# A change to a kernel

A Trainium2 kernel in Tile for eight cores. Each change is traced through the code before it is run; then its result is given, and at the end why.

## The inputs

From the reference program:

~~~python
D_MODEL = 2048
BATCH = 1
SEQ = 512
DEPTH = 1
HG_HEADS = 8
HG_DK = 128
HG_DV = 128
HG_FDIM = HG_HEADS * HG_DK
HG_WIDTH = HG_HEADS * HG_DV
HG_CHUNK = 64
NSA_HEADS = 16
NSA_KV = 4
NSA_HG = NSA_HEADS // NSA_KV
HEAD_DIM = 128
NSA_WIDTH = NSA_HEADS * HEAD_DIM
NSA_KVW = NSA_KV * HEAD_DIM
CMP_LEN = 32
CMP_STRIDE = 16
CMP_HIDDEN = 512
SEL_LEN = 64
SEL_TOPK = 16
WINDOW = 512
Q_BLOCK = 128
ROPE_THETA = 500000.0
ROT_DIM = HEAD_DIM // 4
EPS = 1e-6
IN_SPLITS = (HG_FDIM, HG_FDIM, HG_WIDTH, HG_WIDTH,
             NSA_WIDTH,
             NSA_KVW, NSA_KVW, NSA_KVW, NSA_KVW, NSA_KVW, NSA_KVW,
             3 * NSA_HEADS, NSA_WIDTH,
             2 * D_MODEL)
IN_COLS = sum(IN_SPLITS)
kernel_name = "hgrn2_nsa_gated_hybrid"
_first_inputs = setup_float32
_narrow_inputs = setup_float32
~~~

The reference program's inputs, by name, type and shape, before any split over the cores:

~~~text
x: bfloat16 [1, 512, 2048]
norm_w: bfloat16 [1, 2048]
w_in: bfloat16 [1, 2048, 15408]
hg_lb_logits: bfloat16 [2, 1024]
hg_norm_w: bfloat16 [1, 128]
cmp_k_pos: bfloat16 [1, 32, 128]
cmp_k_w1: bfloat16 [1, 4096, 512]
cmp_k_b1: bfloat16 [1, 512]
cmp_k_w2: bfloat16 [1, 512, 128]
cmp_v_pos: bfloat16 [1, 32, 128]
cmp_v_w1: bfloat16 [1, 4096, 512]
cmp_v_b1: bfloat16 [1, 512]
cmp_v_w2: bfloat16 [1, 512, 128]
w_branch_hg: bfloat16 [1, 1024, 2048]
w_branch_nsa: bfloat16 [1, 2048, 2048]
w_out: bfloat16 [1, 2048, 2048]
final_norm_w: bfloat16 [2048]
~~~

## The kernel

This version passes the check below.

~~~python
import numpy as np
from concourse import bass, mybir
BF = mybir.dt.bfloat16
F32 = mybir.dt.float32
ACT = mybir.ActivationFunctionType
ALU = mybir.AluOpType
AX = mybir.AxisListType
ALL8 = ("core_a", "core_b", "hbm")
HG_Q, HG_F, HG_I, HG_Z = 0, 1024, 2048, 3072
NQ, KCMP, KSLC, GATE, NZ, MG = 4096, 6144, 7168, 9216, 9264, 11312
NEG = -1e30
def input_shard_spec():
    return {
        "cmp_k_w1": (None, "hbm", ("core_a", "core_b")),
        "cmp_v_w1": (None, "hbm", ("core_a", "core_b")),
        "w_branch_hg": (None, None, ALL8),
        "w_branch_nsa": (None, None, ALL8),
        "w_out": (None, None, ALL8),
        "final_norm_w": (ALL8,),
    }
def _bf16(a):
    import ml_dtypes
    return np.ascontiguousarray(a, dtype=np.float32).astype(ml_dtypes.bfloat16)
def _bc(ap, dim, n):
    shape = list(ap.shape)
    assert shape[dim] == 1, shape
    shape[dim] = n
    return ap.broadcast_to(shape)
def _consts():
    p = np.arange(128)
    ident = np.eye(128)
    neg = np.where(p[None, :] > p[:, None], NEG, 0.0)
    masks = []
    for h in (1, 2, 4, 8, 16, 32, 64):
        u = np.arange(64)
        t = (u // h) * 2 * h + h + u % h
        masks.append(((p[:, None] // (2 * h)) == (t[None, :] // (2 * h))) & ((p[:, None] // h) % 2 == 0))
    masks = np.concatenate(masks, 1).astype(np.float64)
    cm = np.zeros((128, 4, 32))
    for qt in range(4):
        tt = qt * 128 + p[:, None]
        n = np.arange(32)[None, :]
        cm[:, qt] = (n < 31) & (n * 16 + 31 <= tt)
    cmneg = np.where(cm > 0, 0.0, NEG)
    early = ident
    late = np.concatenate([neg, masks, cmneg.reshape(128, 128), cm.max(2)], 1)
    inv = 500000.0 ** (-np.arange(0, 32, 2) / 32.0)
    ang = np.float32(np.arange(512))[None, :] * np.float32(inv)[:, None]
    c, sn = np.cos(ang), np.sin(ang)
    C, S = np.concatenate([c, c], 0), np.concatenate([-sn, sn], 0)
    keys, plain = np.stack([C, S], 1), np.stack([np.ones_like(C), np.zeros_like(S)], 1)
    rope = np.stack([keys, plain, keys * 128 ** -0.5]).astype(np.float32)
    nat = np.stack([keys, plain]).transpose(0, 3, 2, 1).reshape(2, 4, 128, 2, 32).transpose(0, 2, 3, 1, 4).astype(np.float32)
    return _bf16(early), _bf16(late), rope, np.ascontiguousarray(nat)
def kernel(tc, ins, outs):
    nc = tc.nc
    out = outs[0]
    w_in = ins["w_in"][0].rearrange("(k p) c -> p k c", p=128)
    early_np, late_np, rope_np, nat_np = _consts()
    early_d = nc.inline_tensor(early_np, name="c_early")
    late_d = nc.inline_tensor(late_np, name="c_late")
    rope_d = nc.inline_tensor(rope_np, name="c_rope")
    nat_d = nc.inline_tensor(nat_np, name="c_nat")
    SCALE = 128 ** -0.5
    from contextlib import ExitStack
    with ExitStack() as es:
        cp = es.enter_context(tc.sbuf_pool(name="cp", bufs=1))
        wk = es.enter_context(tc.sbuf_pool(name="wk", bufs=2))
        pm = es.enter_context(tc.psum_pool(name="pm", bufs=3))
        pq = es.enter_context(tc.psum_pool(name="pq", bufs=2))
        pt = es.enter_context(tc.psum_pool(name="pt", bufs=2))
        po = es.enter_context(tc.psum_pool(name="po", bufs=1))
        def T(shape, dt, name, tag=None, bufs=None):
            return cp.tile(shape, dt, name=name, tag=tag or name, bufs=bufs)
        def W(shape, dt, name, tag, bufs):
            return wk.tile(shape, dt, name=name, tag=tag, bufs=bufs)
        def fA(shape, name):
            return W(shape, F32, name, "fA", 3)
        xnT = [T([128, 4, 512], BF, f"xnT{c}", f"rx{c}") for c in range(4)]
        rsr = T([1, 2, 8, 64], BF, "rsr")
        cmpb = T([128, 10, 512], BF, "cmpb", "rc0")
        kvr = T([128, 8, 512], BF, "kvr", "rkva")
        kvs = T([128, 8, 512], BF, "kvs", "rkvb")
        hidr = T([128, 8, 2, 32], F32, "hidr")
        oga = T([128, 8, 512], BF, "oga")
        DEP = mybir.DependencyInfo(mybir.DependencyClass.Sync, mybir.DependencyReason.DATA)
        NOSYNC = mybir.DependencyInfo(mybir.DependencyClass.NoSync, mybir.DependencyReason.DATA)
        loads = []
        gate = []
        def after(inst, on):
            tc.add_manual_dep(inst.ins, on.ins.name, DEP, reason="load order")
        def D(out, in_):
            i = nc.sync.dma_start(out=out, in_=in_)
            if len(loads) >= 3:
                after(i, loads[-3])
            for g in gate:
                after(i, g)
            gate.clear()
            loads.append(i)
            return i
        D0 = nc.sync.dma_start
        D1 = nc.scalar.dma_start
        early = T([128, 128], BF, "early")
        nw16 = T([16, 128], BF, "nw16")
        ident = early[:, 0:128]
        xs = [T([128, 2048], BF, "xs0", "xs"), T([128, 2048], BF, "xs1", "xsn")]
        xs += [W([128, 2048], BF, f"xs{i}", "ot", 2) for i in (2, 3)]
        def xload(c):
            D0(out=xs[c][:].rearrange("p (t d) -> p t d", t=4),
               in_=ins["x"][0].rearrange("(t p) d -> p t d", p=128)[:, :, c * 512:(c + 1) * 512])
        xload(0)
        D0(out=early[:], in_=early_d[:, :])
        D1(out=nw16[:], in_=ins["norm_w"].rearrange("o (k p) -> (o k) p", p=128))
        pid_a = nc.scalar.partition_id()
        pid = nc.sync.partition_id()
        x64 = T([128, 1024], BF, "x64", "og2")
        D1(out=x64[:], in_=ins["x"][0, bass.ds(pid_a * 64, 64), :].rearrange("t (h d) -> (t h) d", h=2))
        pid_t = nc.tensor.partition_id()
        pid_v = nc.vector.partition_id()
        w_sw = T([128, 16, 256], BF, "w_sw", "wb", 3)
        for c in range(4):
            if c:
                xload(c)
            D0(out=w_sw[:, 4 * c:4 * c + 4, :], in_=w_in[:, 4 * c:4 * c + 4, bass.ds(pid * 256 + KSLC, 256)])
        vec = T([43, 128], BF, "vec")
        half = pid % 2
        def wload(name, pieces, split=2):
            n = sum(b for _, b in pieces)
            t = T([128, 16, n], BF, name, "ws" if n < 200 else "wb", 4 if n < 200 else 3)
            step = 16 // split
            for i in range(split):
                o = 0
                for base, width in pieces:
                    D(out=t[:, i * step:(i + 1) * step, o:o + width],
                      in_=w_in[:, i * step:(i + 1) * step, bass.ds(base, width)])
                    o += width
            return t
        mhalf = T([128, 1], F32, "mhalf")
        nc.gpsimd.memset(mhalf[:], -0.5)
        def rsqrt(dst, src, scale, shape):
            tmp = fA(list(shape), "rs_tmp")
            nc.vector.tensor_scalar(out=tmp[:], in0=src, scalar1=scale, scalar2=1e-6, op0=ALU.mult, op1=ALU.add)
            nc.gpsimd.tensor_tensor(out=dst, in0=tmp[:], in1=mhalf[0:shape[0], :].broadcast_to(list(shape)), op=ALU.pow)
        cst = {}
        def open_cc(bufs, sems):
            if "cm" in cst:
                cst["cm"].__exit__(None, None, None)
            cst["cm"] = tc.collective(replica_groups=[list(range(8))], shared_outs=[t[:] for t in bufs], sems=sems)
            cst["cc"] = cst["cm"].__enter__()
            cst["sems"] = iter(cst["cc"].sems)
        open_cc([rsr, cmpb, kvr, hidr, oga], 5)
        def bcast(dst, src, pat, acq=None, **kw):
            s, cc = next(cst["sems"]), cst["cc"]
            if kw.get("a2a"):
                inc = cc.remote_dma_broadcast_einops(dst, src, remote_sem=s, rearrange=pat)
            else:
                inc = cc.remote_dma_broadcast_einops(dst, src, remote_sem=s, repeat=pat)
            cst["trig"] = next(i for i in reversed(nc.cur_bb.bb.instructions) if "RemoteDMABroadcast" in type(i).__name__)
            cc.wait_inc(s, inc, acquire=[acq if acq is not None else dst])
        epst = T([128, 1], F32, "epst")
        nc.gpsimd.memset(epst[:], 1e-6)
        def rstd_act(dst, src, scale, n):
            nc.scalar.activation(dst, src, ACT.Sqrt, bias=epst[0:n, :], scale=scale)
            nc.vector.reciprocal(out=dst, in_=dst)
        zt = T([128, 512], BF, "zt", "og")
        nc.vector.memset(zt[:], 0.0)
        wps = pm.tile([128, 512], F32, name="mm")
        for _ in range(8):
            nc.tensor.matmul(wps[:], zt[:, 0:128], zt[:], start=True, stop=True)
        wact = T([128, 1], F32, "wact")
        nc.scalar.activation(wact[:], zt[:, 0:1], ACT.Tanh)
        onesb = T([128, 128], BF, "onesb")
        nc.gpsimd.memset(onesb[:], 1.0)
        ones1 = onesb[:, 0:1]
        nwp = pt.tile([128, 16], BF, name="tr")
        nc.tensor.transpose(nwp[:], nw16[:], ident[0:16, 0:16])
        nwT = T([128, 16], F32, "nwT")
        nc.vector.tensor_copy(out=nwT[:], in_=nwp[:])
        e64 = T([128, 64], BF, "e64")
        ev = ident.rearrange("p (t h) -> p t h", h=2)
        nc.vector.tensor_tensor(out=e64[:], in0=ev[:, :, 0], in1=ev[:, :, 1], op=ALU.add)
        swps = [pm.tile([128, 512], F32, name="mm") for _ in range(2)]
        def xtrans(c):
            xv = xs[c][:].rearrange("p (t d) -> p t d", t=4)
            for j in range(4):
                k = c * 4 + j
                tp = (pt, pq)[k % 2].tile([128, 4, 128], BF, name=("tr", "sq")[k % 2])
                for tt in range(4):
                    nc.tensor.transpose(tp[:, tt, :], xv[:, tt, j * 128:(j + 1) * 128], ident)
                tv = tp[:].rearrange("p a b -> p (a b)")
                if k % 2:
                    nc.scalar.activation(xnT[c][:, j, :], tv, ACT.Copy, scale=nwT[:, k:k + 1])
                else:
                    nc.vector.tensor_scalar(out=xnT[c][:, j, :], in0=tv, scalar1=nwT[:, k:k + 1], scalar2=None, op0=ALU.mult)
        swp = [t[:].rearrange("p (t c) -> p t c", t=2) for t in swps]
        swl = [None, None]
        def sw_mm(c):
            for k in range(4 * c, 4 * c + 4):
                for tt in range(4):
                    b = tt // 2
                    m = nc.tensor.matmul(swp[b][:, tt % 2, :], xl(k, tt), w_sw[:, k, :], start=(k == 0 and tt % 2 == 0),
                                         stop=(k == 15 and tt % 2 == 1))
                    if swl[b] is not None:
                        tc.add_manual_dep(m.ins, swl[b].ins.name, NOSYNC, reason="one accumulation group of the bank")
                    swl[b] = m
        def xr(k):
            return xnT[k // 4][:, k % 4, :]
        def xl(k, tt):
            return xnT[k // 4][:, k % 4, tt * 128:(tt + 1) * 128]
        xtrans(0)
        ss = T([128, 1], F32, "ss")
        nc.scalar.activation(x64[:], x64[:], ACT.Square, accum_out=ss[:])
        ssh = T([128, 1], BF, "ssh")
        nc.vector.tensor_copy(out=ssh[:], in_=ss[:])
        ssl = T([128, 1], BF, "ssl")
        nc.vector.tensor_tensor(out=ssl[:], in0=ss[:], in1=ssh[:], op=ALU.subtract)
        xtrans(1)
        sw_mm(0)
        rcol = po.tile([64, 1], F32, name="o")
        nc.tensor.matmul(rcol[:], e64[:], ssh[:], start=True, stop=False)
        nc.tensor.matmul(rcol[:], e64[:], ssl[:], start=False, stop=True)
        rsf = T([64, 1], F32, "rsf")
        rsqrt(rsf[:], rcol[:], 1.0 / 2048, [64, 1])
        xtrans(2)
        sw_mm(1)
        rhl = T([64, 2], BF, "rhl")
        nc.vector.tensor_copy(out=rhl[:, 0:1], in_=rsf[:])
        nc.vector.tensor_tensor(out=rhl[:, 1:2], in0=rsf[:], in1=rhl[:, 0:1], op=ALU.subtract)
        rrow = po.tile([1, 2, 64], F32, name="o")
        for a in range(2):
            nc.tensor.matmul(rrow[:, a, :], rhl[:, a:a + 1], ident[0:64, 0:64], start=True, stop=True)
        rss = T([1, 2, 64], BF, "rss")
        nc.vector.tensor_copy(out=rss[:], in_=rrow[:])
        bcast(rsr[:], rss[:], "R p a t -> S p a R t")
        xtrans(3)
        sw_mm(2)
        sw_mm(3)
        ropes = {}
        def rope_load(i, var):
            t = T([32, 2, 512], F32, f"rope{i}")
            D(out=t[:], in_=rope_d[2] if var is None else rope_d[bass.ds(var, 1), :, :, :].squeeze(0))
            ropes[i] = t
        w_f = wload("w_f", [(pid * 128 + HG_F, 128)])
        rnat = T([128, 2, 4, 32], F32, "rnat")
        D(out=rnat[:], in_=nat_d[bass.ds((pid // 2) % 2, 1), :, :, :, :].squeeze(0))
        D0(out=vec[0:1, :], in_=ins["hg_norm_w"][:, :])
        D0(out=vec[1:3, :], in_=ins["hg_lb_logits"][:, bass.ds(pid * 128, 128)])
        D0(out=vec[3:7, :], in_=ins["cmp_k_b1"][0].rearrange("(a b) -> a b", b=128))
        D0(out=vec[7:11, :], in_=ins["cmp_v_b1"][0].rearrange("(a b) -> a b", b=128))
        D0(out=vec[11:27, :], in_=ins["cmp_k_pos"][0, bass.ds(half * 16, 16), :])
        D0(out=vec[27:43, :], in_=ins["cmp_v_pos"][0, bass.ds(half * 16, 16), :])
        w_hq = wload("w_hq", [(pid * 128 + HG_Q, 128)])
        w_cmp = wload("w_cmp", [(pid * 128 + KCMP, 128)])
        rope_load(0, pid // 4)
        w_nq = wload("w_nq", [(pid * 256 + NQ, 256)])
        rope_load(2, None)
        w_v = wload("w_v", [(pid * 128 + HG_I, 128), (pid * 6 + GATE, 6)])
        late = T([128, 708], BF, "late")
        D(out=late[:], in_=late_d[:, :])
        neg = late[:, 0:128]
        masks = late[:, 128:576]
        cmneg = late[:, 576:704].rearrange("p (q n) -> p q n", q=4)
        seen = late[:, 704:708]
        w_hz = wload("w_hz", [(pid * 128 + HG_Z, 128)])
        w1 = []
        def w1load(nm):
            t = T([128, 16, 128], BF, nm + "s", "ws", 4)
            for i in range(2):
                D(out=t[:, 8 * i:8 * i + 8, :], in_=ins[nm][0].rearrange("(l d) h -> d l h", d=128)[:, 8 * i:8 * i + 8, :])
            w1.append(t)
        w1load("cmp_k_w1")
        w_nz = wload("w_nz", [(pid * 256 + NZ, 256)])
        w1load("cmp_v_w1")
        w2 = []
        for nm in ("cmp_k_w2", "cmp_v_w2"):
            t = T([128, 4, 128], BF, nm + "s")
            D(out=t[:], in_=ins[nm][0].rearrange("(q h) d -> h q d", h=128))
            w2.append(t)
        w_m0 = wload("w_m0", [(pid * 256 + MG, 256)])
        w_m1 = wload("w_m1", [(pid * 256 + MG + 2048, 256)])
        wbh = T([128, 8, 256], BF, "wbh", "ws", 4)
        D(out=wbh[:], in_=ins["w_branch_hg"][0].rearrange("(k p) c -> p k c", p=128))
        wbn = T([128, 16, 256], BF, "wbn", "wb", 3)
        D(out=wbn[:], in_=ins["w_branch_nsa"][0].rearrange("(k p) c -> p k c", p=128))
        wo = T([128, 16, 256], BF, "wo", "wb", 3)
        D(out=wo[:], in_=ins["w_out"][0].rearrange("(k p) c -> p k c", p=128))
        xres = T([128, 4, 256], BF, "xres")
        D(out=xres[:], in_=ins["x"][0].rearrange("(t p) c -> p t c", p=128)[:, :, bass.ds(pid * 256, 256)])
        fnw = T([128, 256], BF, "fnw")
        D(out=fnw[:], in_=_bc(ins["final_norm_w"].rearrange("(o c) -> o c", o=1), 0, 128))
        vps = pt.tile([128, 44], BF, name="tr")
        nc.tensor.transpose(vps[:, 0:43], vec[:], ident[0:43, 0:43])
        vT = T([128, 43], F32, "vT")
        nc.scalar.activation(vT[:], vps[:, 0:43], ACT.Copy)
        hgw = T([128, 1], F32, "hgw")
        nc.gpsimd.tensor_scalar(out=hgw[:], in0=vT[:, 0:1], scalar1=0.5, scalar2=None, op0=ALU.mult)
        lbd = T([128, 1], F32, "lbd")
        nc.gpsimd.tensor_sub(out=lbd[:], in0=vT[:, 1:2], in1=vT[:, 2:3])
        lbt = T([128, 1], F32, "lbt")
        nc.scalar.activation(lbt[:], lbd[:], ACT.Tanh, scale=0.5)
        fa = T([128, 1], F32, "fa")
        fb = T([128, 1], F32, "fb")
        nc.gpsimd.tensor_scalar(out=fa[:], in0=lbt[:], scalar1=0.25, scalar2=0.75, op0=ALU.mult, op1=ALU.add)
        nc.gpsimd.tensor_scalar(out=fb[:], in0=lbt[:], scalar1=-0.25, scalar2=0.25, op0=ALU.mult, op1=ALU.add)
        def projT(w, c0, n=128, name="mm", behind=None, at=11):
            ps = pm.tile([128, 512], F32, name=name)
            for k in range(16):
                i = nc.tensor.matmul(ps[0:n, :], w[:, k, c0:c0 + n], xr(k), start=(k == 0), stop=(k == 15))
                if behind and k == at:
                    tc.add_manual_dep(behind.ins, i.ins.name, NOSYNC, reason="its input is late")
            return ps
        def norm(ps):
            t = fA([128, 512], "nrm")
            nc.vector.tensor_tensor(out=t[:], in0=ps[:], in1=rbc[:], op=ALU.mult)
            return t
        def rope_evac(ps, dst, tC, tS, scale):
            ps = norm(ps)
            nc.scalar.activation(dst, ps[:], ACT.Copy, scale=scale)
            t1 = fA([32, 512], "t1")
            nc.gpsimd.tensor_tensor(out=t1[:], in0=ps[0:32, :], in1=tC, op=ALU.mult)
            t2 = fA([32, 512], "t2")
            nc.vector.stream_shuffle(out=t2[:], in_=ps[0:32, :], mask=[(m + 16) % 32 for m in range(32)])
            nc.vector.tensor_tensor(out=t2[:], in0=t2[:], in1=tS, op=ALU.mult)
            nc.vector.tensor_tensor(out=dst[0:32], in0=t1[:], in1=t2[:], op=ALU.add)
        rps = pq.tile([128, 512], F32, name="sq")
        rps3 = rps[:].rearrange("p (r t) -> p r t", r=8)
        for a in range(2):
            rmm = nc.tensor.matmul(rps3, onesb[0:1, :], rsr[:, a], start=(a == 0), stop=(a == 1))
        rbc = T([128, 512], F32, "rbc")
        nc.scalar.activation(rbc[:], rps[:], ACT.Copy)
        rst = T([128, 4], F32, "rst")
        rtp = po.tile([128, 4], F32, name="o")
        for tt in range(4):
            for a in range(2):
                nc.tensor.matmul(rtp[:, tt:tt + 1], rsr[:, a, 2 * tt:2 * tt + 2, :], onesb[0:1, 0:1], start=(a == 0), stop=(a == 1))
        nc.vector.tensor_copy(out=rst[:], in_=rtp[:])
        rsth = T([128, 4], F32, "rsth")
        nc.vector.tensor_scalar(out=rsth[:], in0=rst[:], scalar1=0.5, scalar2=None, op0=ALU.mult)
        z32 = T([128, 4, 2, 32], F32, "z32")
        knv = kvs[:, 0:4:2, :].rearrange("p u (t c) -> p t u c", t=4)
        for tt in range(4):
            v = swp[tt // 2][:, tt % 2, :].rearrange("p (u c) -> p u c", u=2)
            nc.scalar.activation(z32[:, tt], v[:, :, 0:32], ACT.Copy, scale=rst[:, tt:tt + 1])
            nc.scalar.activation(knv[:, tt], v, ACT.Copy, scale=rst[:, tt:tt + 1])
        zr = T([128, 4, 2, 32], F32, "zr")
        zt2 = T([128, 4, 2, 32], F32, "zt2")
        for a in range(2):
            sl, so = slice(16 * a, 16 * a + 16), slice(16 - 16 * a, 32 - 16 * a)
            nc.vector.tensor_tensor(out=zt2[:, :, :, sl], in0=z32[:, :, :, so], in1=_bc(rnat[:, 1, :, sl].unsqueeze(2), 2, 2), op=ALU.mult)
        nc.gpsimd.tensor_tensor(out=zr[:], in0=z32[:], in1=_bc(rnat[:, 0].unsqueeze(2), 2, 2), op=ALU.mult)
        nc.vector.tensor_tensor(out=knv[:, :, :, 0:32], in0=zr[:], in1=zt2[:], op=ALU.add)
        for i in range(2):
            nc.gpsimd.tensor_copy(out=kvs[:, 2 * i + 1, :], in_=kvs[:, 2 * i, :])
            nc.gpsimd.tensor_copy(out=kvs[:, 2 * i + 4:2 * i + 6, :], in_=kvs[:, 2 * i:2 * i + 2, :])
        bcast(kvr[:], kvs[:], "R p S t -> S p R t", a2a=True)
        ps = projT(w_f, 0)
        z = norm(ps)
        th = fA([128, 512], "th")
        nc.scalar.activation(th[:], z[:], ACT.Tanh, scale=0.5)
        HF = T([128, 2064], F32, "HF")
        Fp, Gs, kf, qf = (HF[:, 512 * i:512 * i + 512] for i in range(4))
        nfb = T([128, 1], F32, "nfb")
        nc.vector.tensor_scalar(out=nfb[:], in0=fb[:], scalar1=-1.0, scalar2=None, op0=ALU.mult)
        nc.scalar.activation(Fp[:], th[:], ACT.Identity, scale=fb[:], bias=fa[:])
        nc.scalar.activation(kf[:], th[:], ACT.Identity, scale=nfb[:], bias=fb[:])
        nc.gpsimd.memset(Gs[:], 1.0)
        kbf = T([128, 512], BF, "kbf")
        nc.scalar.activation(kbf[:], kf[:], ACT.Copy)
        ps = projT(w_hq, 0)
        nc.vector.tensor_tensor(out=qf[:], in0=ps[:], in1=rbc[:], op=ALU.mult)
        qbf = T([128, 512], BF, "qbf")
        nc.scalar.activation(qbf[:], qf[:], ACT.Copy)
        QK = []
        QKT = T([128, 9, 512], BF, "QKT")
        h = 1
        for l in range(9):
            t = QKT[:, l, :]
            def vw(a):
                return a[:].rearrange("p (b two h) -> p b two h", two=2, h=h)
            up, lo = vw(t)[:, :, 1, :], vw(t)[:, :, 0, :]
            nc.gpsimd.tensor_tensor(out=up, in0=vw(qf)[:, :, 1, :], in1=vw(Fp)[:, :, 1, :], op=ALU.mult)
            nc.vector.tensor_tensor(out=lo, in0=vw(kf)[:, :, 0, :], in1=vw(Gs)[:, :, 0, :], op=ALU.mult)
            QK.append(t)
            if l < 8:
                nb = 512 // (2 * h)
                fv, gv = vw(Fp), vw(Gs)
                nc.vector.tensor_tensor(out=gv[:, :, 0, :], in0=gv[:, :, 0, :],
                                        in1=_bc(fv[:, :, 1, h - 1:h], 2, h), op=ALU.mult)
                nc.vector.tensor_tensor(out=fv[:, :, 1, :], in0=fv[:, :, 1, :],
                                        in1=_bc(fv[:, :, 0, h - 1:h], 2, h), op=ALU.mult)
            h *= 2
        kcsb = T([128, 512], BF, "kcsb")
        ps = projT(w_cmp, 0)
        rope_evac(ps, kcsb[:], ropes[0][:, 0, :], ropes[0][:, 1, :], 1.0)
        nc.gpsimd.memset(cmpb[:, 0, :], 0.0)
        nc.gpsimd.memset(cmpb[:, 9, :], 0.0)
        bcast(cmpb[:, 1:9, :], kcsb[:], "R p t -> S p R t")
        nq = T([128, 2, 512], BF, "nq")
        for i in range(2):
            ps = projT(w_nq, i * 128)
            rope_evac(ps, nq[:, i, :], ropes[2][:, 0, :], ropes[2][:, 1, :], SCALE)
        hv = T([128, 4, 128], BF, "hv")
        gates = T([128, 4, 6], F32, "gates")
        for e in range(2):
            for o in (0, 16):
                nc.gpsimd.tensor_copy(out=cmpb[:, 9 * e, o:o + 16], in_=vT[:, 11 + 16 * e:27 + 16 * e])
        half_t = pid_t % 2
        hsrc = T([128, 4, 2, 2, 32], F32, "hsrc", "mine")
        for tt in range(4):
            ps = pm.tile([128, 512], F32, name="mm")
            for k in range(16):
                nc.tensor.matmul(ps[:, 0:134], xl(k, tt), w_v[:, k, :], start=(k == 0), stop=(k == 15))
            nc.scalar.activation(hv[:, tt, :], ps[:, 0:128], ACT.Copy, scale=rst[:, tt:tt + 1])
            nc.scalar.activation(gates[:, tt, :], ps[:, 128:134], ACT.Tanh, scale=rsth[:, tt:tt + 1])
        gat = T([128, 4, 6], F32, "gat")
        nc.vector.tensor_scalar(out=gat[:], in0=gates[:], scalar1=1.0, scalar2=None, op0=ALU.add)
        gv0 = T([128, 4, 2], F32, "gv0")
        nc.vector.tensor_tensor(out=gv0[:], in0=gat[:].rearrange("p t (h b) -> p t h b", h=2)[:, :, :, 0],
                                in1=_bc(seen.unsqueeze(2), 2, 2), op=ALU.mult)
        hz = T([128, 512], BF, "hz")
        z = norm(projT(w_hz, 0))
        tz = fA([128, 512], "tz")
        nc.scalar.activation(tz[:], z[:], ACT.Tanh, scale=0.5)
        nc.vector.scalar_tensor_tensor(out=hz[:], in0=tz[:], scalar=1.0, in1=z[:], op0=ALU.add, op1=ALU.mult)
        PX = T([128, 6, 128], BF, "PX")
        ps = pq.tile([128, 512], F32, name="sq")
        pv = ps[:].rearrange("p (l t) -> p l t", l=4)
        nc.tensor.matmul(pv[:, 0, :], QK[7][:, 0:128], QK[7][:, 128:256], start=True, stop=True)
        nc.tensor.matmul(pv[:, 1:3, :], QK[8][:, 0:128], QK[8][:, 256:512], start=True, stop=True)
        nc.scalar.activation(PX[:, 0:3, :], pv[:, 0:3, :], ACT.Copy)
        ps = pq.tile([128, 512], F32, name="sq")
        pv = ps[:].rearrange("p (l t) -> p l t", l=4)
        nc.tensor.matmul(pv[:, 0:2, :], QK[8][:, 128:256], QK[8][:, 256:512], start=True, stop=True)
        nc.tensor.matmul(pv[:, 2, :], QK[7][:, 256:384], QK[7][:, 384:512], start=True, stop=True)
        nc.scalar.activation(PX[:, 3:6, :], pv[:, 0:3, :], ACT.Copy)
        ps = pq.tile([128, 512], F32, name="sq")
        for tt in range(4):
            sl = slice(tt * 128, (tt + 1) * 128)
            nc.tensor.matmul(ps[:, sl], kbf[:, sl], qbf[:, sl], start=True, stop=True)
        PD = T([128, 4, 128], BF, "PD")
        nc.vector.tensor_tensor(out=PD[:], in0=ps[:].rearrange("p (l t) -> p l t", l=4), in1=_bc(ident.unsqueeze(1), 1, 4),
                                op=ALU.mult)
        def upper(a, h):
            return a.rearrange("p (b two h) -> p b two h", two=2, h=h)[:, :, 1, :]
        Ps = []
        for tt in range(4):
            sl = slice(tt * 128, (tt + 1) * 128)
            P = T([128, 448], BF, f"P{tt}")
            ps = pq.tile([128, 512], F32, name="sq")
            for l in range(7):
                nc.tensor.matmul(ps[:, l * 64:(l + 1) * 64], QK[l][:, sl], upper(QK[l][:, sl], 1 << l), start=True, stop=True)
            nc.vector.tensor_tensor(out=P[:], in0=ps[:, 0:448], in1=masks, op=ALU.mult)
            Ps.append(P)
        oh = pm.tile([128, 512], F32, name="mm")
        chain = [nc.tensor.matmul(oh[:, 0:128], hv[:, 0, :], PD[:, 0, :], start=True, stop=False)]
        def pv_mm(*a, **kw):
            i = nc.tensor.matmul(*a, start=False, **kw)
            tc.add_manual_dep(i.ins, chain[-1].ins.name, NOSYNC, reason="one accumulation group of the bank")
            chain.append(i)
        for tt in range(1, 4):
            pv_mm(oh[:, tt * 128:(tt + 1) * 128], hv[:, tt, :], PD[:, tt, :], stop=False)
        pv_mm(oh[:, 128:512], hv[:, 0, :], PX[:, 0:3, :], stop=False)
        pv_mm(oh[:, 256:512], hv[:, 1, :], PX[:, 3:5, :], stop=False)
        pv_mm(oh[:, 384:512], hv[:, 2, :], PX[:, 5, :], stop=False)
        for tt in range(4):
            for l in range(7):
                pv_mm(upper(oh[:, tt * 128:(tt + 1) * 128], 1 << l), hv[:, tt, :], Ps[tt][:, l * 64:(l + 1) * 64],
                      stop=(tt == 3 and l == 6))
        okv = T([128, 4, 512], BF, "okv", "xsn")
        kvv = kvr[:].rearrange("p (kind h) t -> p kind h t", h=2)
        nc.vector.tensor_copy(out=okv[:].unsqueeze(2), in_=kvv[:, :, bass.ds(pid_v // 4, 1), :])
        vnat = [okv[:, 2 * b + 1, :].rearrange("p (t c) -> p t c", t=4) for b in range(2)]
        kT = T([128, 2, 512], BF, "kT")
        for b in range(2):
            tp = pt.tile([128, 4, 128], BF, name="tr")
            for kt in range(4):
                nc.tensor.transpose(tp[:, kt, :], okv[:, 2 * b, kt * 128:(kt + 1) * 128], ident)
            nc.scalar.activation(kT[:, b, :], tp[:].rearrange("p a b -> p (a b)"), ACT.Copy)
        on = [T([128, 2, 256], BF, f"on{i}") for i in range(2)]
        acc = T([128, 4, 256], F32, "acc", "rope0")
        ona = [T([128, 8, 2, 256], BF, f"ona{i}", f"rc{i}") for i in range(2)]
        nz = T([128, 2, 512], BF, "nz", "og2")
        mg = T([128, 4, 512], BF, "mg", "xs")
        mallt = [T([128, 2, 8, 2, 128], BF, f"mall{i}", f"rkv{'ab'[i]}") for i in range(2)]
        fint = [T([128, 2, 8, 129], F32, f"fint{i}", ("QKT", "HF")[i]) for i in range(2)]
        fin = [fint[i // 2][:, i % 2] for i in range(4)]
        mall = [mallt[i // 2][:, i % 2] for i in range(4)]
        plan, now = {}, [0]
        def at(delay, f):
            plan.setdefault(now[0] + delay, []).append(f)
        items = [(hf, hd, j, b) for hf in range(2) for hd in range(2) for j in range(2) for b in range(2)]
        st = [{} for _ in items]
        outp = {}
        def scores(n):
            hf, hd, j, b = items[n]
            qt = 2 * hf + j
            nk = (qt + 1) * 128
            sp = pq.tile([128, 512], F32, name="sq")
            q = nq[:, hd, qt * 128:(qt + 1) * 128]
            nc.tensor.matmul(sp[:, 0:nk], q, kT[:, b, 0:nk], start=True, stop=True)
            st[n].update(s=sp, nk=nk, qt=qt)
        def rowmax(n):
            sp, nk = st[n]["s"], st[n]["nk"]
            nc.vector.tensor_tensor(out=sp[:, nk - 128:nk], in0=sp[:, nk - 128:nk], in1=neg, op=ALU.add)
            m = W([128, 1], F32, "m", "m", 4)
            nc.vector.tensor_reduce(out=m[:], in_=sp[:, 0:nk], axis=AX.X, op=ALU.max, negate=True)
            st[n]["m"] = m
        def expo(n):
            sp, nk = st[n]["s"], st[n]["nk"]
            p = W([128, 512], BF, "p", "p", 3)
            l = W([128, 1], F32, "l", "l", 4)
            nc.scalar.activation(p[:, 0:nk], sp[:, 0:nk], ACT.Exp, bias=st[n]["m"][:], accum_out=l[:])
            st[n].update(p=p, l=l)
        def weights(n):
            hf, hd, j, b = items[n]
            gi = hd * 3 + 1 + b
            r = W([128, 1], F32, "r", "r", 4)
            nc.vector.reciprocal(out=r[:], in_=st[n]["l"][:])
            d = W([128, 128], BF, "dw", "dw", 3)
            nc.gpsimd.tensor_scalar(out=d[:], in0=ident, scalar1=r[:], scalar2=gat[:, st[n]["qt"], gi:gi + 1],
                                    op0=ALU.mult, op1=ALU.mult)
            st[n]["d"] = d
        def flip(n):
            tp = pt.tile([128, 4, 128], F32, name="tr")
            for kt in range(st[n]["qt"] + 1):
                nc.tensor.matmul(tp[:, kt, :], st[n]["p"][:, kt * 128:(kt + 1) * 128], st[n]["d"][:], start=True, stop=True)
            st[n]["tp"] = tp
        def flipped(n):
            k = st[n]["qt"] + 1
            pT = W([128, 4, 128], BF, "pT", "pT", 3)
            nc.scalar.activation(pT[:, 0:k], st[n]["tp"][:, 0:k], ACT.Copy)
            st[n]["pT"] = pT
        def values(n):
            hf, hd, j, b = items[n]
            if (j, b) == (0, 0):
                outp[hf, hd] = po.tile([128, 256], F32, name="o")
            op_ = outp[hf, hd]
            qt = st[n]["qt"]
            for kt in range(qt + 1):
                nc.tensor.matmul(op_[:, j * 128:(j + 1) * 128], vnat[b][:, kt, :], st[n]["pT"][:, kt, :],
                                 start=(b == 0 and kt == 0), stop=(b == 1 and kt == qt))
            if (j, b) == (1, 1):
                nc.scalar.activation(acc[:, 2 * hf + hd, :], op_[:], ACT.Copy)
        def gated(ps, dst):
            tz = fA([128, 512], "tz")
            def first():
                z = norm(ps)
                at(1, lambda: nc.scalar.activation(tz[:], z[:], ACT.Tanh, scale=0.5))
                at(2, lambda: nc.vector.scalar_tensor_tensor(out=dst, in0=tz[:], scalar=1.0, in1=z[:], op0=ALU.add, op1=ALU.mult))
            at(1, first)
        def merge_gate(ps, i):
            def first():
                z = norm(ps)
                at(1, lambda: nc.scalar.activation(mg[:, i, :], z[:], ACT.Tanh, scale=0.5))
            at(2, first)
        def hidden_out(lpv, i):
            g0 = 1 - i
            pc = 0 if i == 0 else 4
            def out():
                for d in range(2):
                    nc.scalar.activation(hsrc[:, :, d, i, 0:31], lpv[:, g0:g0 + 4, :], ACT.Copy)
                    nc.scalar.activation(hsrc[:, :, d, i, 31:32], _bc(lpv[:, pc:pc + 1, 0:1], 1, 4), ACT.Copy)
                if i:
                    bcast(hidr[:], hsrc[:].rearrange("p g d k n -> p (g d) k n"), "R p S k n -> S p R k n", a2a=True)
            at(1, out)
        def filler():
            for u in FILL:
                if u[0] == "n":
                    i = int(u[1])
                    lps = (pt.tile([128, 512], F32, name="tr") if i else po.tile([128, 256], F32, name="o"))
                    lpv = lps[:, 0:155].rearrange("p (g n) -> p g n", g=5)
                    cv = cmpb[:, 5 * i:5 * i + 5, bass.ds(half_t * 16, 496)].rearrange("p g (n i) -> p g n i", i=16)
                    ps = pm.tile([128, 512], F32, name="mm")
                    for k in range(16):
                        nc.tensor.matmul(ps[:], w_nz[:, k, i * 128:(i + 1) * 128], xr(k), start=(k == 0), stop=(k == 15))
                        nc.tensor.matmul(lpv, w1[i][:, k, :], cv[:, :, :, k], start=(k == 0), stop=(k == 15))
                        if k == 15:
                            hidden_out(lpv, i)
                            gated(ps, nz[:, i, :])
                        yield
                else:
                    i = int(u[1])
                    ps = pm.tile([128, 512], F32, name="mm")
                    for k in range(16):
                        nc.tensor.matmul(ps[:], (w_m0, w_m1)[i // 2][:, k, (i % 2) * 128:(i % 2) * 128 + 128], xr(k),
                                         start=(k == 0), stop=(k == 15))
                        if k == 15:
                            merge_gate(ps, i)
                        yield
        fl = filler()
        def fill(n):
            for _ in range(n):
                next(fl, None)
        hg = {}
        def hg0():
            hg["osq"] = T([128, 512], BF, "osq", "PX")
            nc.scalar.activation(hg["osq"][:], oh[:], ACT.Square)
        def hg1():
            ops = pt.tile([128, 4], F32, name="tr")
            for tt in range(4):
                nc.tensor.matmul(ops[:, tt:tt + 1], hg["osq"][:, tt * 128:(tt + 1) * 128], ones1, start=True, stop=True)
            ors = T([128, 4], F32, "ors")
            rsqrt(ors[:], ops[:], 1.0 / 128, [128, 4])
            hg["dg"] = T([128, 4, 128], BF, "dgh", "PD")
            nc.gpsimd.tensor_tensor(out=hg["dg"][:], in0=_bc(ident.unsqueeze(1), 1, 4), in1=_bc(ors[:].unsqueeze(2), 2, 128),
                                    op=ALU.mult)
        def hg2():
            rp = pt.tile([128, 512], F32, name="tr")
            nc.tensor.matmul(rp[:], onesb[:], hg["dg"][:], start=True, stop=True)
            hzr = fA([128, 512], "hzr")
            nc.vector.scalar_tensor_tensor(out=hzr[:], in0=hz[:], scalar=hgw[:], in1=rp[:], op0=ALU.mult, op1=ALU.mult)
            og = T([128, 512], BF, "og")
            nc.vector.tensor_tensor(out=og[:], in0=hzr[:], in1=oh[:], op=ALU.mult)
            bcast(oga[:], og[:], "R p t -> S p R t")
        hr = hidr[:].rearrange("p (q d) k n -> p q d k n", d=2)
        hx = T([128, 4, 2, 32], F32, "hx")
        hx2 = T([128, 4, 2, 32], F32, "hx2")
        hid = T([128, 4, 3, 32], BF, "hid")
        kc = T([128, 32], BF, "kc")
        vc = T([64, 128], BF, "vc")
        sc = T([128, 4, 2, 32], F32, "sc")
        scb = T([128, 4, 2, 32], BF, "scb")
        scT = T([64, 4, 128], BF, "scT")
        cp_ = {}
        def c0():
            pre = T([128, 4, 2, 32], F32, "pre")
            nc.vector.tensor_tensor(out=pre[:], in0=hr[:, :, 0], in1=hr[:, :, 1], op=ALU.add)
            b1 = vT[:, 3:11].rearrange("p (k q) -> p q k", k=2)
            pb = T([128, 4, 2], F32, "pb")
            nc.vector.tensor_tensor(out=pb[:], in0=pre[:, :, :, 31], in1=b1, op=ALU.add)
            nc.vector.tensor_tensor(out=hx[:], in0=pre[:], in1=_bc(pb[:].unsqueeze(3), 3, 32), op=ALU.add)
        def c0s():
            nc.scalar.activation(hx2[:], hx[:], ACT.Square, scale=0.044715 ** 0.5)
        def c0y():
            nc.vector.scalar_tensor_tensor(out=hx2[:], in0=hx2[:], scalar=1.0, in1=hx[:], op0=ALU.add, op1=ALU.mult)
        def c0a():
            nc.scalar.activation(hx2[:], hx2[:], ACT.Tanh, scale=0.7978845608028654)
        def c1():
            nc.vector.scalar_tensor_tensor(out=hid[:, :, 0:2, :], in0=hx2[:], scalar=1.0, in1=hx[:], op0=ALU.add, op1=ALU.mult)
            nc.vector.tensor_copy(out=hid[:, :, 2, :], in_=hid[:, :, 1, :])
        def c2():
            ps = pt.tile([128, 512], F32, name="tr")
            for q in range(4):
                nc.tensor.matmul(ps[:, 0:32], w2[0][:, q, :], hid[:, q, 0, :], start=(q == 0), stop=(q == 3))
            for q in range(4):
                nc.tensor.matmul(ps[0:64, 128:256], hid[:, q, 1:3, :], w2[1][:, q, :], start=(q == 0), stop=(q == 3))
            nc.vector.tensor_scalar(out=kc[:], in0=ps[:, 0:32], scalar1=0.5, scalar2=None, op0=ALU.mult)
            nc.vector.tensor_scalar(out=vc[:], in0=ps[0:64, 128:256], scalar1=0.5, scalar2=None, op0=ALU.mult)
        def c3():
            ps = pt.tile([128, 512], F32, name="tr")
            sv = ps[:, 0:256].rearrange("p (q h n) -> p q h n", q=4, h=2)
            for qt in range(4):
                for hd in range(2):
                    nc.tensor.matmul(sv[:, qt, hd, :], nq[:, hd, qt * 128:(qt + 1) * 128], kc[:], start=True, stop=True)
            nc.vector.tensor_tensor(out=sc[:], in0=sv, in1=_bc(cmneg.unsqueeze(2), 2, 2), op=ALU.add)
            mx = T([128, 4, 2], F32, "mx")
            nc.vector.tensor_reduce(out=mx[:], in_=sc[:], axis=AX.X, op=ALU.max)
            nc.vector.tensor_tensor(out=sc[:], in0=sc[:], in1=_bc(mx[:].unsqueeze(3), 3, 32), op=ALU.subtract)
        def c3a():
            nc.scalar.activation(sc[:], sc[:], ACT.Exp)
        def c4():
            lsum = T([128, 4, 2], F32, "lsum")
            nc.vector.tensor_reduce(out=lsum[:], in_=sc[:], axis=AX.X, op=ALU.add)
            nc.vector.reciprocal(out=lsum[:], in_=lsum[:])
            nc.vector.tensor_tensor(out=lsum[:], in0=lsum[:], in1=gv0[:], op=ALU.mult)
            nc.vector.tensor_tensor(out=scb[:], in0=sc[:], in1=_bc(lsum[:].unsqueeze(3), 3, 32), op=ALU.mult)
        def c5():
            tp = pt.tile([64, 4, 128], BF, name="tr")
            for qt in range(4):
                nc.tensor.transpose(tp[:, qt, :], scb[:, qt], ident)
            nc.vector.tensor_copy(out=scT[:], in_=tp[:])
        def finish(hf):
            for hd in range(2):
                av = acc[:, 2 * hf + hd, :]
                ps = pt.tile([128, 256], F32, name="tr")
                nc.tensor.matmul(ps[:], vc[hd * 32:hd * 32 + 32, :], scT[hd * 32:hd * 32 + 32, 2 * hf:2 * hf + 2, :],
                                 start=True, stop=True)
                nc.vector.tensor_tensor(out=av, in0=ps[:], in1=av, op=ALU.add)
                nc.vector.scalar_tensor_tensor(out=on[hf][:, hd, :], in0=av, scalar=0.25,
                                               in1=nz[:, hd, hf * 256:(hf + 1) * 256], op0=ALU.mult, op1=ALU.mult)
            bcast(ona[hf][:], on[hf][:], "R p j t -> S p R j t")
        N = len(items)
        FILL = ("n0", "n1", "m0", "m1", "m2", "m3")
        STEPS = {-3: [hg0], -1: [hg1], 1: [hg2], 9: [c0], 10: [c0y], 11: [c1], 12: [lambda: open_cc([*ona, *mallt, *fint], 10)], 13: [c3], 14: [c4],
                 16: [lambda: finish(0)], 19: [lambda: finish(1)]}
        PRE = {10: c0s, 11: c0a, 14: c3a}
        AFTER = {12: c2, 15: c5}
        for n, fs in STEPS.items():
            plan.setdefault(n, []).extend(fs)
        with tc.manual_schedule(engines={mybir.EngineType.DVE, mybir.EngineType.Activation, mybir.EngineType.PE,
                                         mybir.EngineType.Pool}):
            for n in range(-3, N + 16):
                now[0] = n
                if 0 <= n - 3 < N:
                    values(n - 3)
                if 0 <= n - 2 < N:
                    flip(n - 2)
                if 0 <= n < N:
                    scores(n)
                if 0 <= n - 2 < N:
                    flipped(n - 2)
                if n in PRE:
                    PRE[n]()
                if 0 <= n - 1 < N:
                    weights(n - 1)
                if 0 <= n < N:
                    rowmax(n)
                    expo(n)
                for f in plan.get(n, ()):
                    f()
                fill(4)
                if n in AFTER:
                    AFTER[n]()
            fill(99)
            for n in range(N + 16, N + 20):
                now[0] = n
                for f in plan.get(n, ()):
                    f()
        m1s = {}
        def branch_hg(tp, hs=(0, 1)):
            ph = pq.tile([128, 2, 2, 128], F32, name="sq")
            for h in hs:
                ts = slice((2 * tp + h) * 128, (2 * tp + h) * 128 + 128)
                for ct in range(2):
                    cs = slice(ct * 128, ct * 128 + 128)
                    for r in range(8):
                        nc.tensor.matmul(ph[:, h, ct, :], wbh[:, r, cs], oga[:, r, ts], start=(r == 0), stop=(r == 7))
            for h in hs:
                tt = 2 * tp + h
                m1s[tt] = W([128, 2, 128], F32, "m1", "m1", 4)
                nc.vector.scalar_tensor_tensor(out=m1s[tt][:], in0=mg[:, 0:2, tt * 128:tt * 128 + 128], scalar=1.0, in1=ph[:, h],
                                               op0=ALU.add, op1=ALU.mult)
        def branch(tt):
            hf, js = tt // 2, slice((tt % 2) * 128, (tt % 2) * 128 + 128)
            ts = slice(tt * 128, tt * 128 + 128)
            pn = pt.tile([128, 2, 128], F32, name="tr")
            m1 = m1s[tt]
            for ct in range(2):
                cs = slice(ct * 128, ct * 128 + 128)
                for r in range(8):
                    for j in range(2):
                        nc.tensor.matmul(pn[:, ct, :], wbn[:, 2 * r + j, cs], ona[hf][:, r, j, js],
                                         start=(r == 0 and j == 0), stop=(r == 7 and j == 1))
            m2 = fA([128, 2, 128], "m2")
            nc.vector.scalar_tensor_tensor(out=m2[:], in0=mg[:, 2:4, ts], scalar=1.0, in1=pn[:], op0=ALU.add, op1=ALU.mult)
            mer = W([128, 2, 128], BF, "mer", "mer", 2)
            nc.vector.tensor_tensor(out=mer[:], in0=m1[:], in1=m2[:], op=ALU.add)
            bcast(mall[tt], mer[:], "R p c t -> S p R c t")
        ots = [W([128, 8, 256], BF, "ot", "ot", 2) for _ in range(2)]
        ots += [T([128, 8, 256], BF, "ot2", "xsn"), T([128, 8, 256], BF, "ot3", "xs")]
        def wout(tt):
            ps = pm.tile([128, 512], F32, name="mm")
            for r in range(8):
                for ct in range(2):
                    nc.tensor.matmul(ps[:, 0:256], mall[tt][:, r, ct, :], wo[:, 2 * r + ct, :],
                                     start=(r == 0 and ct == 0), stop=(r == 7 and ct == 1))
            hres = fA([128, 256], "hres")
            nc.vector.scalar_tensor_tensor(out=hres[:], in0=ps[:, 0:256], scalar=0.5, in1=xres[:, tt, :],
                                           op0=ALU.mult, op1=ALU.add)
            fs = T([128, 129], F32, f"fs{tt}")
            hsq = fA([128, 256], "hsq")
            nc.scalar.activation(hsq[:], hres[:], ACT.Square, accum_out=fs[:, 128:129])
            nc.vector.tensor_tensor(out=fs[:, 0:128].bitcast(BF), in0=hres[:], in1=fnw[:], op=ALU.mult)
            bcast(fin[tt][:], fs[:], "R p c -> S p R c")
        frs = [T([128, 1], F32, f"fr{i}") for i in range(4)]
        def pre(tt):
            st = wk.tile([128, 1], F32, name="st")
            nc.vector.tensor_reduce(out=st[:], in_=fin[tt][:, :, 128], axis=AX.X, op=ALU.add)
            rstd_act(frs[tt][:], st[:], 1.0 / 2048, 128)
        def post(tt):
            ot = ots[tt]
            fv = fin[tt][:].bitcast(BF)
            if tt == 3:
                for a, b, c in ((0, 3, 4), (4, 6, 8)):
                    nc.vector.tensor_scalar(out=ot[:, a:b], in0=fv[:, a:b, 0:256], scalar1=frs[tt][:], scalar2=None, op0=ALU.mult)
                    nc.scalar.activation(ot[:, b:c], fv[:, b:c, 0:256], ACT.Copy, scale=frs[tt][:])
                    nc.sync.dma_start(out=out[0, tt * 128:(tt + 1) * 128, a * 256:c * 256].rearrange("p (r c) -> p r c", c=256),
                                      in_=ot[:, a:c])
                return
            nc.vector.tensor_scalar(out=ot[:, 0:5], in0=fv[:, 0:5, 0:256], scalar1=frs[tt][:], scalar2=None, op0=ALU.mult)
            nc.scalar.activation(ot[:, 5:8], fv[:, 5:8, 0:256], ACT.Copy, scale=frs[tt][:])
            nc.sync.dma_start(out=out[0, tt * 128:(tt + 1) * 128, :].rearrange("p (r c) -> p r c", r=8), in_=ot[:])
        with tc.manual_schedule(engines={mybir.EngineType.DVE, mybir.EngineType.Activation, mybir.EngineType.PE,
                                         mybir.EngineType.Pool}):
            nc.scalar.activation(wact[:], mg[:, 3, 0:1], ACT.Sqrt, bias=epst[:], scale=0.0)
            branch_hg(0, (0,))
            branch(0)
            branch_hg(0, (1,))
            branch(1)
            wout(0)
            branch_hg(1, (0,))
            branch_hg(1, (1,))
            branch(2)
            pre(0)
            post(0)
            branch(3)
            wout(1)
            wout(2)
            pre(1)
            wout(3)
            post(1)
            pre(2)
            post(2)
            pre(3)
            post(3)
        cst["cm"].__exit__(None, None, None)
~~~

## The check

Each version is built for the chip and then run in the instruction-level simulator with its race detector on. The run must end, and the outputs must be finite and agree with the reference within bounds. A version can fail by a data race, a semaphore race, a deadlock, NaN or inf, wrong values, a read of memory that it has not written, or a refusal by the build. The simulator fills memory that was never written with NaN and refuses most reads of bytes that still belong to an earlier tile. Tile gives a tile its slot at its first write; tiles of one tag take their slots in the order in which the code first writes them, while other ready work may be reordered; a deadlock over slots is found when the kernel is built.

## Change 1, to the kernel above

~~~diff
--- before.py
+++ after.py
@@ -670,14 +670,14 @@
                 nc.tensor.transpose(tp[:, qt, :], scb[:, qt], ident)
             nc.vector.tensor_copy(out=scT[:], in_=tp[:])
         def finish(hf):
+            av = acc[:, 2 * hf:2 * hf + 2, :]
+            ps = pt.tile([128, 2, 256], F32, name="tr")
             for hd in range(2):
-                av = acc[:, 2 * hf + hd, :]
-                ps = pt.tile([128, 256], F32, name="tr")
-                nc.tensor.matmul(ps[:], vc[hd * 32:hd * 32 + 32, :], scT[hd * 32:hd * 32 + 32, 2 * hf:2 * hf + 2, :],
+                nc.tensor.matmul(ps[:, hd, :], vc[hd * 32:hd * 32 + 32, :], scT[hd * 32:hd * 32 + 32, 2 * hf:2 * hf + 2, :],
                                  start=True, stop=True)
-                nc.vector.tensor_tensor(out=av, in0=ps[:], in1=av, op=ALU.add)
-                nc.vector.scalar_tensor_tensor(out=on[hf][:, hd, :], in0=av, scalar=0.25,
-                                               in1=nz[:, hd, hf * 256:(hf + 1) * 256], op0=ALU.mult, op1=ALU.mult)
+            nc.vector.tensor_tensor(out=av, in0=ps[:], in1=av, op=ALU.add)
+            nc.vector.scalar_tensor_tensor(out=on[hf][:], in0=av, scalar=0.25, in1=nz[:, :, hf * 256:(hf + 1) * 256],
+                                           op0=ALU.mult, op1=ALU.mult)
             bcast(ona[hf][:], on[hf][:], "R p j t -> S p R j t")
         N = len(items)
         FILL = ("n0", "n1", "m0", "m1", "m2", "m3")
@@ -790,8 +790,8 @@
             wout(0)
             branch_hg(1, (0,))
             branch_hg(1, (1,))
+            pre(0)
             branch(2)
-            pre(0)
             post(0)
             branch(3)
             wout(1)
~~~

### Trace

1. The diff, hunk by hunk.
 - Hunk 1, `finish(hf)`: two `[128, 256]` F32 tiles of tag `tr` in `pt` become one `[128, 2, 256]` F32 tile. The matmuls write `ps[:, hd, :]`. One add and one `scalar_tensor_tensor` cover both heads, over `acc[:, 2*hf:2*hf+2, :]`, `nz[:, :, ...]` and `on[hf][:]`.
 - Hunk 2: `pre(0)` moves from after `branch(2)` to before it. It touches `fin[0]`, `st`, `frs[0]`, and the DVE order.

2. Shapes in hunk 1. `av` is `[128,2,256]` from `acc` `[128,4,256]`: planes 0 and 1 for hf=0, planes 2 and 3 for hf=1. `nz[:, :, 0:256]` or `[256:512]` is `[128,2,256]`, and `on[hf]` is `[128,2,256]`. The element pairing by hd matches the old code. The add has one PSUM input (`ps`) and an SBUF one, and the second instruction has two SBUF inputs starting at partition 0. The shapes and operands are consistent.

3. Space. The new tile takes 2·256·4 = 2048 bytes per partition, exactly one bank. The pool banks stay 3+2+2+1 = 8. Each matmul writes 256 fp32 columns, within a bank. `finish` now takes one `tr` slot where it took two, so slot pressure falls.

4. Do the readers come after the writers? Items 0 to 7 are hf=0; the last, n=7, runs `values` at step 10, writing `acc[:, 1]`. `finish(0)` runs at step 16. Item 15 runs `values` at step 18, and `finish(1)` runs at 19 after it. `nz` plane 1 comes from filler "n1", whose 16 units end around step 4, with `gated` closing three steps later. `scT` and `vc` come from `c5` (AFTER 15) and `c2` (AFTER 12). All bytes are written before step 16.

5. Accumulation bits. Both matmuls have `start=True, stop=True`. The second one's start clears written-bits for the whole bank over the same four quadrants, but not data, and nothing accumulates on the first half afterwards. So columns 0–255 keep their values and the clearing is harmless.

6. Can the two matmuls write the bank at once? The operands decide this:
 `nc.tensor.matmul(ps[:, hd, :], vc[hd * 32:hd * 32 + 32, :], scT[hd * 32:hd * 32 + 32, 2 * hf:2 * hf + 2, :], ...)`.
 For hd=0, `vc[0:32]` and `scT[0:32]` start at partition 0 with K=32, which is row tile 0. For hd=1 they start at partition 32, also K=32, which is row tile 32. Both outputs span 128 partitions, columns 0–255 and 256–511 of the same bank. The Trainium skill's tensor engine page says small-K matmuls at different row groups run concurrently, about 4 ns apart, while each streams 256 columns for over 100 ns. So the two write streams overlap in time.

7. Does anything order them? Both are on TensorE, so Tile gives them queue order, and no DVE or ACT instruction touches `ps` between them. No `add_manual_dep` is present, and even the NOSYNC kind would not be a completion wait. The Trainium skill's PSUM page states that different row tiles may not access one bank at the same time, that software must synchronise them, and that doing so raises `PSUM_COLLISION` at four or more columns per matmul. Disjoint columns do not help, since both writes touch all four quadrants of one bank. In the old code each head had its own `pt.tile`, and so its own bank. This is an unordered PSUM bank conflict, at `finish(0)` and again at `finish(1)`.

8. Do other matmul pairs show that this form is tolerated? `rrow` uses `rhl[:, a:a+1]` with K=64 from partition 0 both times. `rtp` uses K=1 at partition 0. `c2`, `c3`, `hg1` and `branch` use K=128. None places two row tiles in one bank, so the pair in step 6 is new in kind.

9. Hunk 2: could `pre(0)` cause a wait cycle? Its reduce waits for `fin[0]`, whose broadcast comes from `wout(0)` on every core, and that is issued before `pre(0)` on each. `wout(0)` needs `mall[0]` from `branch(0)`, issued earlier too. Nothing in `wout(0)` needs `branch(2)`. DVE merely stalls longer before the `m2` and `mer` of `branch(2)`.

10. Semaphores in hunk 2. `pre` takes none, so the `bcast` order stays ona0, ona1, mall0, mall1, fin0, mall2, mall3, fin1, fin2, fin3: ten of `open_cc(..., 10)`. `frs[0]` still precedes `post(0)`, and the single `st` tile of each `pre` is read within it. Hunk 2 is a reordering without a fault.

11. Weighing. The shapes, bits, space, semaphores and moved `pre(0)` hold. The fault is the pair in step 6: two K=32 matmuls from row tiles 0 and 32 into one bank, unordered. It is met first at step 16 of the attention loop, on any schedule, since no instruction can separate them by data. The forecast is a race report of the bank-conflict kind; the remaining doubt is whether the detector models row tiles, for otherwise the values would be right.

Verdict before the run: it fails with a data race (chance of passing: 12 in 100).

### Result

The version failed with a data race.

~~~text
concourse.bass_interp.WorkerRaceCondition: Worker process crashed during simulation: 1 (exit code 1), 2 (exit code 1), 3 (exit code 1), 4 (exit code 1), 5 (exit code 1), 6 (exit code 1), 7 (exit code 1), 8 (exit code 1)
Worker 1 raised bass_rust.PsumBankConflict: PSUM bank conflict (core 0): PE WRITE(tr_1407) and the earlier PE WRITE(tr_1407) both use PSUM bank 6, partitions 0-31, and nothing orders them: the earlier instruction is PE instruction #1250 and engine PE is only synchronized with PE instructions through #1214. PSUM collision: two Tensor Engine matmuls from different row tiles (stationary operands at SBUF partitions 0 and 32, tiling mode 32x128) write the same PSUM bank quadrant (partitions 0-127 and 0-127) without ordering. The PE array runs different row tiles of one tiling mode concurrently; on  [cut]
Prior Instruction I-1408 :  PE Matmult wait:S[DVE_88]>=144 out=[dt.float32@tr_1407_set:[[512, 128], [1, 256]]] in=[dt.bfloat16@scT_882_set:[[512, 32], [1, 256]], dt.bfloat16@vc_879_set:[[128, 32], [1, 128]]] start_tensor_calc=True stop_tensor_calc=True tile_size=(32, 128) tile_position=(0, 0) ldweights=False  layer=timed_kernel
Current Instruction I-1409 :  PE Matmult out=[dt.float32@tr_1407_set+256:[[512, 128], [1, 256]]] in=[dt.bfloat16@scT_882_set+16384:[[512, 32], [1, 256]], dt.bfloat16@vc_879_set+4096:[[128, 32], [1, 128]]] start_tensor_calc=True stop_tensor_calc=True tile_size=(32, 128) tile_position=(32, 0) ldweights=False  update:S[PE_88]+=5 layer=timed_kernel
Prior Instruction Traceback:
File "kernel.py", line 710, in kernel
f()
File "kernel.py", line 685, in <lambda>
16: [lambda: finish(0)], 19: [lambda: finish(1)]}
File "kernel.py", line 676, in finish
nc.tensor.matmul(ps[:, hd, :], vc[hd * 32:hd * 32 + 32, :], scT[hd * 32:hd * 32 + 32, 2 * h
~~~

## Trying a fix

Step 7 already found this fault. The message's `tr_1407` in PSUM bank 6 is the shared `ps`; I-1408 and I-1409, at tile positions (0, 0) and (32, 0), are the `hd` 0 and 1 matmuls. Each head needs its own PSUM tile; the wide multiply can stay.

~~~diff
--- before.py
+++ after.py
@@ -672,9 +672,9 @@
         def finish(hf):
             av = acc[:, 2 * hf:2 * hf + 2, :]
-            ps = pt.tile([128, 2, 256], F32, name="tr")
             for hd in range(2):
-                nc.tensor.matmul(ps[:, hd, :], vc[hd * 32:hd * 32 + 32, :], scT[hd * 32:hd * 32 + 32, 2 * hf:2 * hf + 2, :],
+                ps = pt.tile([128, 256], F32, name="tr")
+                nc.tensor.matmul(ps[:], vc[hd * 32:hd * 32 + 32, :], scT[hd * 32:hd * 32 + 32, 2 * hf:2 * hf + 2, :],
                                  start=True, stop=True)
-            nc.vector.tensor_tensor(out=av, in0=ps[:], in1=av, op=ALU.add)
+                nc.vector.tensor_tensor(out=av[:, hd, :], in0=ps[:], in1=av[:, hd, :], op=ALU.add)
             nc.vector.scalar_tensor_tensor(out=on[hf][:], in0=av, scalar=0.25, in1=nz[:, :, hf * 256:(hf + 1) * 256],
                                            op0=ALU.mult, op1=ALU.mult)
~~~

The two live `tr` tiles take the two slots of `pt`, so the row tiles write different banks, and each add empties its own tile as in the passing kernel. The joint multiply reads both planes of `acc` after both adds. No SBUF is added and the PSUM pools stay at eight banks. The moved `pre(0)` has not yet been reached by a run; its wait needs only `wout(0)`, issued earlier on every core, so little doubt remains. Chance of passing: 94 in 100.

The patched version passed the check.

The run confirms that a PSUM tile for each head cures the fault, with the joint `scalar_tensor_tensor` kept; the patched version was not run on a chip. No `add_manual_dep` is added. The patch gives up the shared tile and the single add over both heads. The moved `pre(0)` passed together with the rest, and no run tested it alone. The printed code shows no second place to mend.

## Why change 1 failed

The rule that decides the case is in the Trainium skill's PSUM page: different row tiles may not write one bank at the same time, and software must order them. Before the change, each head's own `pt.tile([128, 256], F32, name="tr")` kept the banks apart. A chip would be harmed: the page measured such writes raising error 1004 at four or more fp32 columns per matmul, and here there are 256.

The trace in hindsight. The forecast was right. Steps 6 and 7 decided it, from the operands' start partitions and from the queue order that alone stood between the writes.

One sentence is too wide: step 4 ends with all bytes written before step 16, but plane 3 of `acc` is first written at step 18, by `values(15)`, as that step itself says. It is read by `finish(1)` at 19, so nothing turns on it. Recounted: banks 3+2+2+1 = 8, the tile 2048 bytes, 256 columns at 2.4 GHz about 107 ns, ten broadcasts in the second collective.

The result settles the doubt left in step 11: the detector does model row tiles. The patched version leaves `pre(0)` ahead of `branch(2)`, so steps 9 and 10 agree with that pass in the simulator.

To carry over. When matmuls that had separate PSUM tiles are merged into one tile, check the start partitions of their stationary operands: if these fall in different row tiles of one tiling mode and the outputs share a quadrant of one bank, queue order is not enough, even with disjoint columns.
